# A change to a kernel

A Trainium2 kernel in raw Bass. Each change is traced through the code before it is run; then its result is given, and at the end why.

## The inputs

From the reference program:

~~~python
D_MODEL = 1024
BATCH = 1
SEQ = 128
DEPTH = 1
DEC_BATCH = 1
DEC_SEQ = 512
PAST_LEN = 256
GRID_W = 64
D_MIX = D_MODEL
D_LRU = D_MIX // 2
LRU_BLOCKS = 8
LRU_BW = D_LRU // LRU_BLOCKS
LRU_C = 8.0
CONV_W = 4
CONV_LEFT = 2
D_HGRN = D_MIX - D_LRU
HG_HEADS = 4
HG_DK = D_HGRN // HG_HEADS
HG_DV = D_HGRN // HG_HEADS
CHUNK = 16
N_EXPERTS = 16
EC_CAPACITY_FACTOR = 2
D_EXPERT = D_MODEL
N_MOD = 6
IN_SIZES = (D_LRU, D_LRU, D_HGRN, D_HGRN, D_HGRN, D_HGRN, D_HGRN)
D_IN = sum(IN_SIZES)
EPS = 1e-6
kernel_name = "hybrid_rglru_hgrn2_ec_moe_diffusion_step"
_drawn_inputs = setup_inputs
def setup_inputs(seed: int = 0) -> dict:
    key = jax.random.key(seed)
    ks = jax.random.split(key, 32)
    f32 = jnp.float32
    nrm = lambda k, shape, s: jax.random.normal(k, shape, f32) * s
    u = jax.random.uniform(ks[14], (DEPTH, 2, D_LRU), f32, minval=0.9, maxval=0.999)
    a0 = u ** (1.0 / LRU_C)
    return {
        "x_prompt": nrm(ks[0], (BATCH, SEQ, D_MODEL), 1.0),
        "x_sample": nrm(ks[1], (DEC_BATCH, DEC_SEQ, D_MODEL), 1.0),
        "state_lru": nrm(ks[2], (DEC_BATCH, DEPTH, 2, D_LRU), 0.5),
        "state_hgrn": nrm(ks[3], (DEC_BATCH, DEPTH, 2, HG_HEADS, HG_DK, HG_DV), 0.5),
        "c": nrm(ks[4], (DEC_BATCH, D_MODEL), 1.0),
        "c_ctx": nrm(ks[5], (D_MODEL,), 1.0),
        "w_ada": nrm(ks[6], (DEPTH, D_MODEL, N_MOD * D_MODEL), 0.5 * D_MODEL ** -0.5),
        "b_ada": nrm(ks[7], (DEPTH, N_MOD * D_MODEL), 0.01),
        "norm_mix": 1.0 + nrm(ks[8], (DEPTH, D_MODEL), 0.02),
        "w_in": nrm(ks[9], (DEPTH, D_MODEL, D_IN), D_MODEL ** -0.5),
        "conv_w": nrm(ks[10], (DEPTH, CONV_W, D_LRU), CONV_W ** -0.5),
        "conv_b": nrm(ks[11], (DEPTH, D_LRU), 0.01),
        "lru_wa": nrm(ks[12], (DEPTH, 2, LRU_BLOCKS, LRU_BW, LRU_BW), LRU_BW ** -0.5),
        "lru_ba": nrm(ks[13], (DEPTH, 2, D_LRU), 0.01),
        "lru_wx": nrm(ks[15], (DEPTH, 2, LRU_BLOCKS, LRU_BW, LRU_BW), LRU_BW ** -0.5),
        "lru_bx": nrm(ks[16], (DEPTH, 2, D_LRU), 0.01),
        "lru_lambda": jnp.log(a0) - jnp.log1p(-a0),
        "norm_lru": 1.0 + nrm(ks[17], (DEPTH, D_LRU), 0.02),
        "hgrn_gamma": nrm(ks[18], (2, DEPTH + 1, D_HGRN), 0.5),
        "norm_hgrn": 1.0 + nrm(ks[19], (DEPTH, HG_DV), 0.02),
        "w_out": nrm(ks[20], (DEPTH, D_MIX, D_MODEL), D_MIX ** -0.5),
        "norm_ffn": 1.0 + nrm(ks[21], (DEPTH, D_MODEL), 0.02),
        "w_router": nrm(ks[22], (DEPTH, D_MODEL, N_EXPERTS), D_MODEL ** -0.5),
        "w_gate": nrm(ks[23], (DEPTH, N_EXPERTS, D_MODEL, D_EXPERT), D_MODEL ** -0.5),
        "w_up": nrm(ks[24], (DEPTH, N_EXPERTS, D_MODEL, D_EXPERT), D_MODEL ** -0.5),
        "w_down": nrm(ks[25], (DEPTH, N_EXPERTS, D_EXPERT, D_MODEL), D_EXPERT ** -0.5),
        "norm_final": 1.0 + nrm(ks[26], (D_MODEL,), 0.02),
    }
def setup_inputs(seed=0):
    import zlib
    import numpy as np
    out = dict(_drawn_inputs(seed))
    spreads = {}
    factors = {'state_lru': 4.627,
     'state_hgrn': 8.0,
     'norm_mix': 3.513,
     'lru_ba': 8.0,
     'lru_bx': 8.0,
     'norm_lru': 8.0,
     'norm_hgrn': 8.0,
     'norm_ffn': 7.726,
     'norm_final': 2.785}
    for name, (base, spread) in spreads.items():
        noise = np.random.default_rng([zlib.crc32(name.encode()), seed]).standard_normal(out[name].shape)
        drawn = base * np.exp(spread * noise) if base else spread * noise
        out[name] = __import__('jax').numpy.asarray(drawn.astype(out[name].dtype))
    for name, factor in factors.items():
        out[name] = (out[name] * factor).astype(out[name].dtype)
    return out
~~~

## The kernel

This version passes the check below. Parts that the changes do not touch are left out, as marked.

~~~python
import numpy as np
import concourse.bass as bass
from concourse import mybir
from contextlib import ExitStack
F32 = mybir.dt.float32
I32 = mybir.dt.int32
U32 = mybir.dt.uint32
ALU = mybir.AluOpType
ACT = mybir.ActivationFunctionType
AX = mybir.AxisListType
P = 128
D = 1024
KT = D // P
TS, TP = 512, 128
T = TS + TP
NT = T // P
# ... lines 17 to 19 left out
LT = 4
# ... lines 21 to 27 left out
SLOTS = 6
# ... lines 29 to 43 left out
IN_XR, IN_GR, IN_Q, IN_FF, IN_FB, IN_V, IN_OG = range(7)
# ... lines 45 to 47 left out
SLOT_OF, TURNS = {}, [0] * SLOTS
for _what, _slot in LOADS:
    SLOT_OF[_what] = (_slot, TURNS[_slot])
# ... lines 51 to 54 left out
HEAD_TURN = {what: 0 for what in SPARE}
HEAD_USES = [0] * SLOTS
for _n, _what in enumerate(what for what in PAIR_LOADS if what not in SPARE):
    _slot = (1 + _n) % SLOTS
# ... lines 59 to 65 stand in the diff
for _h in range(1, HEADS):
    FILL += [[(IN_Q, _h), (IN_OG, _h)], [(IN_FF, _h), (IN_FB, _h), (IN_V, _h)]]
FILL += [[(IN_GR, 0), (IN_GR, 1)], [(IN_GR, 2), (IN_GR, 3)]]
HEAD0 = [(IN_Q, 0), (IN_OG, 0), (IN_FF, 0), (IN_FB, 0), (IN_V, 0)]
EARLY = FILL[1].pop(0)
USE = {item: n for n, item in enumerate(HEAD0 + [EARLY] + [item for fill in FILL for item in fill])}
# ... lines 72 to 75 left out
def program(nc, x_prompt, x_sample, state_lru, state_hgrn, c, c_ctx, w_ada, b_ada, norm_mix, w_in,
            conv_w, conv_b, lru_wa, lru_ba, lru_wx, lru_bx, lru_lambda, norm_lru, hgrn_gamma,
            norm_hgrn, w_out, norm_ffn, w_router, w_gate, w_up, w_down, norm_final,
            y_prompt, y_sample, new_state_lru, new_state_hgrn):
    h_rows = nc.dram_tensor("h_rows", [T, D], F32).ap()
# ... lines 81 to 83 left out
    with ctx:
# ... lines 85 to 87 left out
        def sem(name):
            return ctx.enter_context(nc.semaphore(name))
        ring = sb("ring", [P, SLOTS, KT, 512])
        wide = ring[:, :, :, :].rearrange("p s (k h) n -> p s k (h n)", h=2)
# ... lines 92 to 127 left out
        stat = sb("stat", [P, 4, NT])
# ... lines 129 to 138 left out
        pa = [ps("pa0"), ps("pa1")]
        p45, p67 = ps("p45"), ps("p67")
        hT = reg_a[:, :].rearrange("p (k t) -> p k t", k=KT)
        acc = reg_a[:, :].rearrange("p (i d) -> p i d", i=NT)
# ... lines 143 to 148 left out
        rg = [[reg_c[:, (4 + d) * T:(5 + d) * T] for d in range(2)], [yT[:, d, :] for d in range(2)]]
        ig = [[reg_c[:, (6 + d) * T:(7 + d) * T] for d in range(2)], [yT[:, 2 + d, :] for d in range(2)]]
# ... lines 151 to 172 left out
        h_tok = [reg_c[:, (1 - b) * D:(2 - b) * D] for b in range(2)]
# ... lines 174 to 201 left out
        def fours(x):
            h = x.shape[1] // 512
            if h == 1:
                return x.rearrange("p (q k) -> p k q", k=4)
            return x.rearrange("p (h q k) -> p h k q", h=h, k=4)
        def in_fours(x):
            h = x.shape[1] // 512
            if h == 1:
                return x.rearrange("p (k q) -> p k q", k=4)
            return x.rearrange("p (h k q) -> p h k q", h=h, k=4)
        xsT = reg_b[:, 0:KT * P].rearrange("p (k n) -> p k n", k=KT)
# ... lines 213 to 218 left out
        spare = {("g", 0, 0): [reg_d[:, 0:D], reg_d[:, D:2 * D], reg_d[:, 4 * D:5 * D], reg_c[:, 3 * D:4 * D]],
                 ("u", 1, 1): [reg_a[:, k4 * D:(k4 + 1) * D] for k4 in range(4)],
# ... lines 221 to 228 left out
        four = [pa[0], pa[1], p45, p67]
        def ada_round(at):
            return at + 1 if at < MIXED else MIXED + (at - MIXED) // 2 + 1
        def x_at(i, late):
# ... lines 233 to 239 stand in the diff
            return p67[:, 640 + P * (n - 2):640 + P * (n - 1)]
        def ada_at(at, turned):
            if at < MIXED:
                a = 512 + 256 * turned + P * (at % 2)
# ... lines 244 to 251 left out
        loaded = [sem(f"ring_loaded{s}") for s in range(SLOTS)] + [sem("spare_up_loaded")]
        spare_rows = sem("spare_gate_and_down_loaded")
        freed = [sem(f"ring_freed{s}") for s in range(SLOTS)] + [sem("spare_used")]
# ... lines 255 to 259 left out
        act_step, dve_step, pool_step = sem("act_step"), sem("dve_step"), sem("pool_step")
# ... lines 261 to 265 left out
        xr_ps, xr_in, conv_done = sem("xr_sums"), sem("conv_input"), sem("conv_done")
        gate_ps, gate_in = sem("gate_sums"), sem("gates_sigmoid")
        gates_done, a_done = sem("lru_gates"), sem("lru_decay")
# ... lines 269 to 282 left out
        hsq, hn_ps, hlog, hstd, hy = sem("head_squares"), sem("head_norm_sums"), sem("head_norm_log"), sem("head_norm_rstd"), sem("head_y_done")
        lst_ps, lst_done = sem("lru_state_turned"), sem("lru_state_row")
        s_xre, rows_in_s, g2_in = sem("x_reloaded"), sem("rows_loaded"), sem("g2_rows_loaded")
# ... lines 286 to 291 stand in the diff
        wrs_done, rb_ps, rb_done = sem("router_scaled"), sem("router_bias_sums"), sem("router_bias")
        topk_s, topk_p = sem("sample_topk_done"), sem("prompt_topk_done")
        slots_ps, rows_s_done, rows_p_done = sem("slots_ps"), sem("sample_slots_done"), sem("prompt_slots_done")
        nf_in = sem("norm_final_loaded")
        acc_store = [sem("sample_residual_stored"), sem("prompt_residual_stored")]
        g_s, g_p = sem("sample_rows_gathered"), sem("prompt_rows_gathered")
# ... lines 298 to 307 left out
        params = dict(c=c, c_ctx=c_ctx, norm_mix=norm_mix, conv_w=conv_w, conv_b=conv_b, lru_ba=lru_ba,
                      lru_bx=lru_bx, lru_lambda=lru_lambda, norm_lru=norm_lru, hgrn_gamma=hgrn_gamma,
                      norm_hgrn=norm_hgrn, norm_ffn=norm_ffn, state_lru=state_lru)
        def col(name, i=0):
            return pv[:, ROW0[name] + i:ROW0[name] + i + 1]
        def cols(name, a=0, b=None):
            n = ROWS_OF[name] if b is None else b
            return pv[:, ROW0[name] + a:ROW0[name] + n]
# ... lines 316 to 324 stand in the diff
            n = PAIR_LOADS.index((m, kh, e))
            s = (FIRST_SLOT + n) % SLOTS
            return s, TURNS[s] + HEAD_USES[s] - 2 + n // SLOTS
        def uses(i, m, kh, e, head):
            s, turn = chunk(m, kh, e, head)
            return freed[s], (2 if s == SLOTS else turn + 1) if head else i * 2 + turn + 1
        def weights(m, kh, e, k4, head):
            s, _ = chunk(m, kh, e, head)
            return wide[:, s, k4, :] if s < SLOTS else spare[(m, kh, e)][k4]
        w_in_v = w_in[0].rearrange("(k p) n -> p k n", p=P)
        w_ada_v = w_ada[0].rearrange("(k p) n -> p k n", p=P)
        w_mix_v = w_ada[0].rearrange("(k p) (g c n) -> p k g c n", p=P, c=MIXED, n=2 * P)
# ... lines 337 to 343 left out
        def _(sp_eng):
            for i in range(NT):
                src = x_sample[0, i * P:(i + 1) * P, :] if i < NT - 1 else x_prompt[0]
                sp_eng.dma_start(x_tok[:, i, :], src).then_inc(s_x[i], 16)
            def mixed(c):
                s = SLOT_OF[("ada", c)][0]
                for g in range(2):
                    sp_eng.dma_start(ring[:, s, :, 2 * P * g:2 * P * g + 2 * P], w_mix_v[:, :, g, c, :]).then_inc(loaded[s], 16)
            def first_columns(a, b, done):
                s = SLOT_OF[("in", IN_XR)][0]
                sp_eng.dma_start(ring[:, s, a:b, :], w_in_v[:, a:b, IN_XR * 512:(IN_XR + 1) * 512]).then_inc(done, 16)
# ... lines 355 to 360 left out
            for what, s in LOADS[1 + MIXED:]:
                kind, i = what
                turn = SLOT_OF[what][1]
                if turn:
                    sp_eng.wait_ge(freed[s], turn)
                src = {"ada": w_ada_v, "in": w_in_v, "out": w_out_v}[kind][:, :, i * 512:(i + 1) * 512]
                sp_eng.dma_start(ring[:, s], src).then_inc(loaded[s], 16)
            def expert_rows(i, m, kh, e):
                wsrc = {"g": w_gate, "u": w_up, "d": w_down}[m][0]
                src = wsrc[bass.ds(i * 2 + e, 1), kh * 512:(kh + 1) * 512, :]
                return src.rearrange("o (p k) n -> p (o k) n", p=P)
            def head_load(m, kh, e):
                s, turn = chunk(m, kh, e, True)
                sp_eng.wait_ge(freed[s], turn)
                sp_eng.dma_start(wide[:, s], expert_rows(0, m, kh, e)).then_inc(loaded[s], 16)
            def spare_row(what, k4, done):
                sp_eng.dma_start(spare[what][k4].unsqueeze(1), expert_rows(0, *what)[:, k4:k4 + 1, :]).then_inc(done, 16)
            head_load("g", 0, 1)
            head_load("g", 1, 0)
            head_load("g", 1, 1)
            sp_eng.wait_ge(hy, HEADS)
            for k4 in range(4):
                spare_row(("g", 0, 0), k4, spare_rows)
            head_load("u", 0, 0)
# ... lines 385 to 396 stand in the diff
            for k4 in range(4):
# ... lines 398 to 409 stand in the diff
                if k4 == 2:
                    sp_eng.wait_ge(slots_ps, 2)
                spare_row(("d", 0, 1), k4, spare_rows)
            for e in range(2):
                head_load("d", 1, e)
            with sp_eng.Fori(1, PAIRS) as i:
                for m, kh, e in PAIR_LOADS:
                    s, turn = chunk(m, kh, e)
                    sp_eng.wait_ge(freed[s], i * 2 + turn)
                    sp_eng.dma_start(wide[:, s], expert_rows(i, m, kh, e)).then_inc(loaded[s], 16)
            sp_eng.dma_start(nf_row, norm_final.partition_broadcast(P)).then_inc(nf_in, 16)
            for e in range(2):
                for kind in range(2):
                    sp_eng.wait_ge(added[e][kind], 16 * (PAIRS - 1))
            for i in range(NT):
                sp_eng.dma_start(acc[:, i, :], sum_rows[i * P:(i + 1) * P, :]).then_inc(back, 16)
            for i in range(NT):
                sp_eng.wait_ge(f_y, i + 1)
                dst = y_sample[0, i * P:(i + 1) * P, :] if i < NT - 1 else y_prompt[0]
                sp_eng.dma_start(dst, acc[:, i, :]).then_inc(y_dma, 16)
            sp_eng.wait_ge(y_dma, NT * 16)
        @block.gpsimd
        def _(pool):
            nc.gpsimd.memset(eps[:, :], EPS).then_inc(s_consts, 1)
            nc.gpsimd.memset(ident[:, :], 0.0).then_inc(pool_step, 1)
            nc.gpsimd.memset(ones[:, :], 1.0).then_inc(s_consts, 1)
            pool.wait_ge(pool_step, 1)
            nc.gpsimd.affine_select(out=ident[:, :], in_=ident[:, :], compare_op=ALU.not_equal, fill=1.0, base=0,
                                    pattern=[[-1, P]], channel_multiplier=1).then_inc(s_consts, 1)
            nc.gpsimd.memset(causal[:, :], 1).then_inc(pool_step, 1)
            pool.wait_ge(pool_step, 2)
# ... lines 441 to 448 left out
            pool.wait_ge(loaded[SLOT_OF[("ada", 2)][0]], loaded_by(SLOT_OF[("ada", 2)][0], 0))
# ... lines 450 to 458 left out
            pool.wait_ge(h_mod, MIXED)
            pool.wait_ge(xt_dve, NT + MIXED)
            nc.gpsimd.tensor_copy(hT_p[:, :, :], hT[:, :, TS:T]).then_inc(pool_step, 1)
# ... lines 462 to 484 left out
            def rows_out(i):
                pool.wait_ge(h_ready, i + 1)
                if i >= 2:
                    pool.wait_ge(h_store[i % 2], 16 * (i // 2))
                nc.gpsimd.tensor_tensor(in_fours(h_tok[i % 2]), fours(acc[:, i, :]),
                                        stat[:, 3, i:i + 1].unsqueeze(2).unsqueeze(3).to_broadcast([P, 2, 4, P]), ALU.mult).then_inc(pool_step, 1)
                pool.wait_ge(pool_step, 4 + i)
                pool.dma_start(h_rows[i * P:(i + 1) * P, :], h_tok[i % 2]).then_inc(h_store[i % 2], 16)
            for i in range(NT - 1):
                rows_out(i)
            pool.wait_ge(empty[0], N_USE // 2 + 1)
            pool.wait_ge(gr_y, LT)
            nc.gpsimd.tensor_tensor(yT[:, 0:LT, TS:T], yT[:, 0:LT, TS:T], gate_p.rearrange("p (j t) -> p j t", j=LT),
                                    ALU.mult).then_inc(gr_y, 1)
            def gather_s(i):
                pool.indirect_dma_start(xg_s, None, h_rows[0:TS, :], bass.IndirectOffsetOnAxis(row_s[:, i:i + 1], 0)).then_inc(g_s, 16)
            def gather_p(i):
                pool.indirect_dma_start(xg_p, None, h_rows, bass.IndirectOffsetOnAxis(row_p[:, i:i + 1], 0)).then_inc(g_p, 16)
            pool.wait_ge(rows_s_done, 1)
# ... lines 504 to 510 stand in the diff
            pool.wait_ge(y_ps, 2 * NT)
            pool.wait_ge(g_p, 16)
            pool.sem_inc(out_free, 1)
# ... lines 514 to 519 left out
            for i in range(PAIRS - 1):
# ... lines 521 to 543 left out
                pool.sem_inc(out_free, 1)
            pool.wait_ge(g_s, 16 * PAIRS)
# ... lines 546 to 548 left out
        def _(pe):
            def mm(out, lhsT, rhs, start=True, stop=True, **kw):
                return nc.tensor.matmul(out, lhsT, rhs, start=start, stop=stop, **kw)
            def wait_load(what):
                s, turn = SLOT_OF[what]
                pe.wait_ge(loaded[s], loaded_by(s, turn))
# ... lines 555 to 561 stand in the diff
                g, j = item
                n, s = USE[item], wait_load(("in", g))
                if ks[0] == 0:
                    wait_pa(n)
                for k in ks:
                    r = mm(pa[n % 2][:, 0:TS], ring[:, s, k, j * P:(j + 1) * P], hT[:, k, 0:TS], k == 0, k == KT - 1)
                if g == IN_GR and ks[-1] == KT - 1:
                    r.then_inc(full, 1)
            def project_prompt(item):
                g, j = item
                if g == IN_GR:
                    return
                n, s = USE[item], SLOT_OF[("in", g)][0]
                for k in range(KT):
                    r = mm(pa[n % 2][:, TS:T], ring[:, s, k, j * P:(j + 1) * P], hT[:, k, TS:T], k == 0, k == KT - 1)
                r.then_inc(full, 1)
                if j == HEADS - 1:
                    pe.wait_ge(full, n + 1)
                    pe.sem_inc(freed[s], 1)
            def project(item):
                project_sample(item)
                project_prompt(item)
            def ada_sum(at):
# ... lines 585 to 594 left out
                r.then_inc(freed[s], 1)
# ... lines 596 to 612 left out
            def xr_sample(j, m):
                s = SLOT_OF[("in", IN_XR)][0]
                pe.wait_ge(xr_first if m == 0 else loaded[s], 16)
                pe.wait_ge(h_mod, m + 1)
                if m == 0:
                    pe.wait_ge(xt_act, NT)
                    pe.wait_ge(xt_dve, NT)
                if j == LT - 1:
                    pe.wait_ge(pv_done, 2)
                for k in (2 * m, 2 * m + 1):
                    mm(four[j][:, 0:TS], ring[:, s, k, j * P:(j + 1) * P], hT[:, k, 0:TS], k == 0, k == KT - 1)
            def xr_prompt(j, ks):
                s = SLOT_OF[("in", IN_XR)][0]
                if j == LT - 1:
                    pe.wait_ge(ada_add, MIXED)
                pe.wait_ge(xt_dve, NT + ks[-1] // 2 + 1)
                for k in ks:
                    r = mm(four[j][:, TS:T], ring[:, s, k, j * P:(j + 1) * P], hT[:, k, TS:T], k == 0, k == KT - 1)
                if ks[-1] == KT - 1:
                    r.then_inc(xr_ps, 1)
                    if j == LT - 1:
                        pe.wait_ge(xr_ps, LT)
                        pe.sem_inc(freed[s], 1)
            def gates(j, d):
                n = 4 * j + 2 * d
# ... lines 638 to 648 stand in the diff
                            at, out = 64 * (hf ^ g), 64 * hf
                            r = mm(gate_at(j, d, g)[out:out + 64, a:b], wbd[at:at + 64, g, d, j, out:out + 64],
                                   (xc[j], x_swap[j % 2])[g][at:at + 64, a:b])
                r.then_inc(gate_ps, 2)
            def lru_sum():
                pe.wait_ge(lsq_done, LT + 1)
                pe.wait_ge(gate_in, 4 * LT)
                mm(p45[:, 0:TS], ones[:, :], sq[0][:, 0:TS])
                mm(p45[:, TS:T], ones[:, :], sq[0][:, TS:T]).then_inc(ln_ps, 1)
                nc.tensor.transpose(p67[0:8, 0:P], lru_last[:, :, :].rearrange("p d j -> p (d j)"), ident[:, :]).then_inc(lst_ps, 1)
            def head_norm(h):
# ... lines 660 to 662 left out
                mm(p45[:, TS:T], ones[:, :], hn[:, TS:T]).then_inc(hn_ps, 1)
# ... lines 664 to 730 left out
            def gate_prompt(a, b):
                s = SLOT_OF[("in", IN_GR)][0]
                if a == 0:
                    pe.wait_ge(pool_step, 3)
                    pe.wait_ge(y_free, 6)
# ... lines 736 to 738 left out
                if b == LT * KT:
                    r.then_inc(full, 1)
                    pe.wait_ge(full, N_USE + 1)
                    pe.sem_inc(freed[s], 1)
            def y_last(half, ks):
                s = SLOT_OF[("out", half)][0]
                for k in ks:
                    if k == LT and half == 0:
                        pe.wait_ge(empty[0], N_USE // 2 + 1)
                    elif k == 0:
                        pe.wait_ge(gr_y, LT + 1)
                    r = mm(pa[0][:, half * 512:half * 512 + 512], yT[:, k, TS:T], ring[:, s, k, :], k == LT, k == LT - 1)
                if k == LT - 1:
                    r.then_inc(y_ps, 1)
            def y_sums(i, a, b):
                m = N_USE + i
                for n in range(a, b):
                    half, at = n // KT, n % KT
                    s = SLOT_OF[("out", half)][0]
                    if at == 0:
# ... lines 759 to 761 left out
                        else:
                            pe.wait_ge(y_free, 2 * (i - 2) + half + 1)
# ... lines 764 to 768 left out
                    if at == KT - 1:
                        r.then_inc(y_ps, 1)
# ... lines 771 to 793 left out
            xr_sample(3, 0)
            ada_turn(1)
            for j in range(3):
                xr_prompt(j, (0, 1))
            xr_sample(0, 1)
            xr_sample(1, 1)
            ada_sum(2)
            xr_sample(2, 1)
            ada_turn(2)
            xr_sample(3, 1)
            for j in range(3):
                xr_prompt(j, (2, 3))
# ... lines 806 to 840 stand in the diff
                    pe.wait_ge(ln_log, 1)
                elif u in ADA_UNIT:
                    pe.wait_ge(sc_done, NSC * u)
                if u in ADA_UNIT:
                    ada_sum(ADA_UNIT[u])
                project_prompt(fill[0])
# ... lines 847 to 941 left out
            gate_prompt(17, 27)
            aff_turn(3)
            gate_prompt(27, 32)
# ... lines 945 to 950 stand in the diff
            for m, src in enumerate((idf_h[1], val_s)):
# ... lines 952 to 959 stand in the diff
                mm(slots_in_p[0:32, 0:8], idf_p[:, 16:48], ident[0:NE, 0:NE:2], True, False)
                mm(slots_in_p[0:32, 0:8], idf_p[:, 0:32], ident[0:NE, 1:NE:2], False, True)
                mm(slots_in_p[0:CP, 8:16], idf_p[:, 16:32], ident[0:NE, 1:NE:2])
# ... lines 963 to 965 left out
            def turn_rows():
                pe.wait_ge(g_s, 16)
# ... lines 968 to 974 left out
            def add_rows(i):
# ... lines 976 to 978 left out
                for half in range(2):
# ... lines 980 to 983 left out
                    else:
                        rows = slice(64 * half, 64 * half + 64)
                        r = mm(dst[:, cols], which[rows, TS:T], out_q[rows, :])
                    r.then_inc(oh_ps, 1)
            def pair(i, head, last=False):
                def use(m, kh):
                    for e in range(2):
                        s, turn = chunk(m, kh, e, head)
                        if s == SLOTS and m == "g":
                            pe.wait_ge(spare_rows, 16 * 4)
                        elif s == SLOTS and m == "u":
                            pe.wait_ge(loaded[s], 16 * 4)
# ... lines 996 to 1002 stand in the diff
                        k = 4 * kh + k4
                        for q in range(P // SW):
                            rows = slice(q * SW, (q + 1) * SW)
                            w = weights(m, kh, q * SW // CS, k4, head)[:, cols]
                            r = mm(dst[rows, cols], xT[:, k, rows], w, k == 0, k == KT - 1)
                    return r
                def prompt_sums(m, kh, xT, dst, steps=(0, 1, 2, 3)):
                    for k4 in steps:
                        k = 4 * kh + k4
                        for q in range(4):
                            half, e = q // 2, q % 2
                            s, _ = chunk(m, kh, e, head)
                            w = weights(m, kh, e, k4, head)[:, half * 512:half * 512 + 512]
                            r = mm(dst[32 * q:32 * q + CP, :], xT(k, e), w, k == 0, k == KT - 1)
                            if k4 == 3 and half == 1:
                                r.then_inc(freed[s], 1)
# ... lines 1019 to 1024 left out
                if head:
# ... lines 1026 to 1031 left out
                    sample_sums("g", 0, 0, xsT, pa[0], (3,))
                    sample_sums("g", 0, 1, xsT, pa[0], (0,))
                    aff_turn(NT - 1)
                    sample_sums("g", 0, 1, xsT, pa[0], (1, 2, 3))
                    use("g", 1)
                    sample_sums("g", 1, 0, xsT, pa[0], (0,))
                    prompt_slots()
                    sample_sums("g", 1, 0, xsT, pa[0], (1, 2, 3)).then_inc(g_ps, 1)
                    sample_sums("g", 1, 1, xsT, pa[0]).then_inc(g_ps, 1)
                    pe.wait_ge(out_done, 3)
                    use("u", 0)
# ... lines 1043 to 1052 stand in the diff
                    use("g", 0)
                    sample_sums("g", 0, 0, xsT, pa[0])
                    sample_sums("g", 0, 1, xsT, pa[0])
                    prompt_sums("g", 0, rows_p, p45[:, 0:512])
                    use("g", 1)
                    sample_sums("g", 1, 0, xsT, pa[0]).then_inc(g_ps, 1)
                    sample_sums("g", 1, 1, xsT, pa[0]).then_inc(g_ps, 1)
# ... lines 1060 to 1062 left out
                    sample_sums("u", 0, 0, xsT, pa[1])
                    sample_sums("u", 0, 1, xsT, pa[1])
                prompt_sums("u", 0, rows_p, p45[:, 512:1024])
                use("u", 1)
                sample_sums("u", 1, 0, xsT, pa[1]).then_inc(u_ps2, 1)
                sample_sums("u", 1, 1, xsT, pa[1]).then_inc(u_ps2, 1)
# ... lines 1069 to 1073 left out
                if not last:
# ... lines 1075 to 1078 left out
                    sample_sums("d", 1, 0, hsT, p67).then_inc(d_ps, 1)
                    sample_sums("d", 1, 1, hsT, p67).then_inc(d_ps, 1)
                    pe.wait_ge(ht2_done, i * 4 + 4)
                    prompt_sums("d", 1, hidden_p, p45[:, 512:1024])
                else:
# ... lines 1084 to 1087 left out
                    sample_sums("d", 1, 0, hsT, p67).then_inc(d_ps, 1)
                    sample_sums("d", 1, 1, hsT, p67).then_inc(d_ps, 1)
# ... lines 1090 to 1098 left out
            pe.wait_ge(y_ps, 2 * NT)
            pe.sem_inc(freed[SLOT_OF[("out", 1)][0]], 1)
            turn_rows()
            acc_turn(NT - 1)
            pe.wait_ge(y_free, 2 * NT)
# ... lines 1104 to 1108 left out
        def _(act):
# ... lines 1110 to 1114 left out
            def A(out, in_, f, **kw):
                return nc.scalar.activation(out, in_, f, **kw)
# ... lines 1117 to 1122 left out
            A(stat[:, 2, 0:1], eps[:, 0:1], ACT.Sqrt).then_inc(rstd_x, 1)
            for i in range(NT):
                act.wait_ge(s_x[i], 16)
                A(yT_rows[:, i, :], x_tok[:, i, :], ACT.Square, accum_out=stat[:, 0, i:i + 1]).then_inc(ss_x, 1)
# ... lines 1127 to 1129 left out
                A(stat[:, 2, i:i + 1], stat[:, 0, i:i + 1], ACT.Sqrt, bias=eps[:, 0:1], scale=1.0 / D).then_inc(rstd_x, 1)
# ... lines 1131 to 1133 left out
            def ada_copy(at):
                if at < MIXED:
                    s, turn = SLOT_OF[("ada", at)]
                    act.wait_ge(freed[s], turn + 1)
                    if at >= 2:
                        act.wait_ge(ada_ps, at - 1)
                    A(ada_sb[:, (at % 2) * P:(at % 2 + 1) * P], ada_at(at, 0), ACT.Copy).then_inc(adr_done, 1)
                    return
                for n in range(2):
                    s, turn = SLOT_OF[("ada", at + n)]
                    act.wait_ge(freed[s], turn + 1)
                act.wait_ge(ada_ps, ada_round(at) - 1)
                A(ada_sb[:, :], p45[:, P:3 * P], ACT.Copy).then_inc(adr_done, 1)
            def x_copy(i, turned):
                act.wait_ge(xt_ps, turned)
                A(hT[:, 4:KT, i * P:(i + 1) * P], x_at(i, 1).rearrange("p (k t) -> p k t", k=4), ACT.Copy).then_inc(xt_act, 1)
# ... lines 1150 to 1157 left out
            A(sp[:, 1, :], sp[:, 0, :], ACT.Exp, scale=-1.0).then_inc(sp_e, 1)
            A(lb[:, :], dgam[:, :], ACT.Sigmoid).then_inc(sp_e, 1)
            A(oml[:, :], dgam[:, :], ACT.Sigmoid, scale=-1.0).then_inc(sp_e, 1)
            ada_copy(2)
            ada_copy(3)
            def conv_input(j):
# ... lines 1164 to 1167 left out
                    act.wait_ge(conv_done, 2 * j - 3)
                ns = ROWS * (GRID_W + 3)
                A(xpad[j % 2][:, 0:ns].rearrange("p (r w) -> p r w", r=ROWS)[:, :, CONV_LEFT:CONV_LEFT + GRID_W],
                  four[j][:, 0:TS].rearrange("p (r w) -> p r w", r=ROWS), ACT.Copy)
# ... lines 1172 to 1187 stand in the diff
                    act.wait_ge(gate_in, 4 * j + 2 * d + 1)
                    A(th[b][d], rg[b][d], ACT.Tanh, scale=sp[:, 3, 4 * d + j:4 * d + j + 1]).then_inc(gates_done, 1)
            def lru_exp(j):
                b = j % 2
                act.wait_ge(gates_done, 2 * j + 2)
                for d in range(2):
                    A(rg[b][d], rg[b][d], ACT.Exp, scale=sp[:, 4, 4 * d + j:4 * d + j + 1]).then_inc(a_done, 1)
# ... lines 1195 to 1198 left out
            def lru_square(j):
                act.wait_ge(lru_done, j + 1)
                act.wait_ge(gate_ps, 4 * LT)
                A(sq[j], xc[j], ACT.Square).then_inc(lsq_done, 1)
            def projected(item):
                g, h = item
                n = USE[item]
                act.wait_ge(full, n + 1)
                src, e = pa[n % 2][:, 0:T], empty[n % 2]
                if g == IN_OG:
                    A(yT[:, LT + h, :], src, ACT.Silu).then_inc(e, 1)
                elif g == IN_GR:
                    A(raw[0][h][:, 0:TS], src[:, 0:TS], ACT.Gelu_apprx_tanh).then_inc(e, 1)
# ... lines 1212 to 1235 stand in the diff
            act.wait_ge(conv_done, LT + 2)
            projected(EARLY)
            act.wait_ge(ln_ps, 1)
            A(a2[0], p45[:, 0:T], ACT.Ln, bias=eps[:, 0:1], scale=1.0 / (LT * P)).then_inc(ln_log, 1)
            act.wait_ge(ln_log, 1)
            A(a2[0], a2[0], ACT.Exp, scale=-0.5).then_inc(ln_rstd, 1)
# ... lines 1242 to 1244 left out
            def head_log(h):
                act.wait_ge(hn_ps, h + 1)
                A(hn[:, :], p45[:, 0:T], ACT.Ln, bias=eps[:, 0:1], scale=1.0 / DK).then_inc(hlog, 1)
            def head_rstd(h):
                act.wait_ge(hlog, h + 1)
                A(hn[:, :], hn[:, :], ACT.Exp, scale=-0.5).then_inc(hstd, 1)
            def v_copy(u):
                act.wait_ge(vt_ps, u + 1)
                A(v_tok, p67[:, 0:T], ACT.Copy).then_inc(vt_done, 1)
            for u in range(UNITS):
                h, d = u // 2, u % 2
                rw, fill = raw[h % 2], FILL[u]
# ... lines 1257 to 1272 left out
                A(lf, W[6], ACT.Ln, bias=lb[:, 4 * d + h:4 * d + h + 1], scale=oml[:, 4 * d + h:4 * d + h + 1]).then_inc(lfk, 1)
# ... lines 1274 to 1287 left out
                A(W[6], W[6], ACT.Exp, scale=-1.0).then_inc(exp_done, 1)
# ... lines 1289 to 1308 left out
                A(k_tok, p67[:, 0:512], ACT.Copy).then_inc(kt_done, 1)
# ... lines 1310 to 1312 left out
            act.wait_ge(pool_step, 3)
            act.dma_start(acc[:, 0:NT - 1, :], x_sample[0].rearrange("(i p) d -> p i d", p=P)).then_inc(s_xre, 16)
            act.dma_start(acc[:, NT - 1, :], x_prompt[0]).then_inc(s_xre, 16)
# ... lines 1316 to 1318 left out
            def rows_in():
                act.wait_ge(xs_ps, 1)
                for k in range(KT // 2, KT):
                    r = A(xsT[:, k, :], p67[:, k * P:(k + 1) * P], ACT.Identity, bias=x_mod[:, 1, 0, k:k + 1],
                          scale=x_mod[:, 0, 0, k:k + 1])
                r.then_inc(xs_done, 1)
            for i in range(NT):
                for half in range(2):
# ... lines 1327 to 1331 left out
                    r = A(dump[half], acc[:, i, half * 512:half * 512 + 512], ACT.Square, accum_out=ss_h[:, half, i:i + 1])
                r.then_inc(ss2, 1)
                act.dma_start(sum_rows[i * P:(i + 1) * P, :], acc[:, i, :]).then_inc(acc_store[int(i == NT - 1)], 16)
                if i == NT - 2:
                    act.wait_ge(ht_ps, i + 1)
                    act.wait_ge(lg_ps, i - 1)
# ... lines 1338 to 1343 stand in the diff
                    if i >= 2:
                        act.wait_ge(lg_ps, i - 1)
                    A(accT[i % 2], p45[:, :], ACT.Copy).then_inc(ht_done, 1)
                act.wait_ge(mx_done, i + 1)
                A(aff[:, i % 2, :], z_rt[:, i % 2, :], ACT.Exp, bias=sm[:, i % 2, 0:1],
                  accum_out=sm[:, i % 2, 1:2]).then_inc(ex_done, 1)
                if i == NT - 2:
                    act.wait_ge(full, N_USE + 1)
                    A(gate_p, pa[0][:, 0:LT * P], ACT.Gelu_apprx_tanh).then_inc(empty[0], 1)
            def hidden(i, head=False):
                for half in range(2):
                    act.wait_ge(g_ps, i * 2 + half + 1)
                    cols_ = slice(half * 512, half * 512 + 512)
                    A(in_fours(hid_s[:, cols_]), fours(pa[0][:, cols_]), ACT.Silu).then_inc(silu_done, 1)
                act.wait_ge(*uses(i, "g", 1, 1, head))
                A(in_fours(hid_p), fours(p45[:, 0:512]), ACT.Silu).then_inc(silu_done, 1)
            def next_rows(i, head=False):
                act.wait_ge(*uses(i - 1, "u", 1, 1, head))
# ... lines 1362 to 1365 left out
                for k in range(KT):
                    r = A(xpT[:, k, :, :].rearrange("p e n -> p (e n)"), x_raw[:, k, P:P + 32], ACT.Identity,
                          bias=x_mod[:, 1, 1, k:k + 1], scale=x_mod[:, 0, 1, k:k + 1])
# ... lines 1369 to 1376 left out
            for i in range(NT):
# ... lines 1378 to 1380 left out
                A(sq_out[i % 2], acc[:, i, :], ACT.Square, accum_out=stat[:, 0, i:i + 1]).then_inc(f_ss, 1)
                act.wait_ge(f_ss, i + 1)
                A(stat[:, 2, i:i + 1], stat[:, 0, i:i + 1], ACT.Sqrt, bias=eps[:, 0:1], scale=1.0 / D).then_inc(f_std, 1)
        @block.vector
        def _(dve):
# ... lines 1386 to 1397 left out
            def x_rows(i):
                dve.wait_ge(rstd_x, i + 2)
                chain(V.reciprocal(stat[:, 3, i:i + 1], stat[:, 2, i:i + 1]))
                V.tensor_scalar(x_tok[:, i, :], x_tok[:, i, :], stat[:, 3, i:i + 1], None, ALU.mult).then_inc(x_norm, 1)
# ... lines 1402 to 1480 left out
            def conv(j):
                dve.wait_ge(xr_in, j + 1)
# ... lines 1483 to 1500 left out
            def swap_halves(j):
                dve.wait_ge(conv_done, 2 * j + 1)
                if j >= 2:
                    dve.wait_ge(gate_ps, 4 * j - 4)
# ... lines 1505 to 1513 left out
            def lru_in(j):
                b = j % 2
                if j == 0:
                    dve.wait_ge(conv_done, LT + 2)
                for d in range(2):
                    dve.wait_ge(gate_in, 4 * j + 2 * d + 2)
# ... lines 1520 to 1569 left out
            def head_out(h):
# ... lines 1571 to 1574 left out
                V.tensor_tensor(yT[:, LT + h, :], yT[:, LT + h, :], o_sum[:, :], ALU.mult).then_inc(hy, 1)
            def gate_sample(j):
                m = USE[(IN_GR, j)]
                dve.wait_ge(empty[m % 2], m // 2 + 1)
                V.tensor_tensor(yT[:, j, 0:TS], yT[:, j, 0:TS], raw[0][j][:, 0:TS], ALU.mult).then_inc(gr_y, 1)
            for u in range(UNITS):
# ... lines 1581 to 1663 left out
                else:
                    dve.wait_ge(o_done, u)
                    V.tensor_tensor(o_sum[:, 0:TS], o_sum[:, 0:TS], p67[:, 0:TS][:, ::-1], ALU.add)
                    V.tensor_tensor(o_sum[:, TS:T], o_sum[:, TS:T], p67[:, TS:T][:, ::-1], ALU.add).then_inc(o_done, 1)
# ... lines 1668 to 1670 left out
            def residual(i, half):
                m, g, cols_ = N_USE + i, int(i == NT - 1), slice(half * 512, half * 512 + 512)
                dve.wait_ge(y_ps, 2 * i + half + 1)
# ... lines 1674 to 1676 left out
                V.tensor_tensor(y_tmp[:, cols_], pa[m % 2][:, cols_], g1r[g][:, cols_], ALU.mult).then_inc(y_free, 1)
                dve.wait_ge(y_free, 2 * i + half + 1)
                V.tensor_tensor(acc[:, i, cols_], acc[:, i, cols_], y_tmp[:, cols_], ALU.add).then_inc(acc_done, 1)
# ... lines 1680 to 1684 left out
            def norm_sum(i):
                dve.wait_ge(ss2, i + 1)
                V.tensor_tensor(stat[:, 1, i:i + 1], ss_h[:, 0, i:i + 1], ss_h[:, 1, i:i + 1], ALU.add).then_inc(h_sc, 1)
            def norm_rstd(i):
                dve.wait_ge(h_std, i + 1)
                V.reciprocal(stat[:, 3, i:i + 1], stat[:, 2, i:i + 1]).then_inc(h_ready, 1)
# ... lines 1691 to 1695 left out
            def softmax(i):
                g = int(i == NT - 1)
                dve.wait_ge(lg_ps, i + 1)
                dve.wait_ge(h_ready, i + 1)
# ... lines 1700 to 1787 left out
            V.tensor_scalar(idf_p[:, 16:32], idf_p[:, 16:32], float(TS), None, ALU.add).then_inc(topk_p, 1)
# ... lines 1789 to 1792 left out
            dve.sem_inc(out_done, 3)
# ... lines 1794 to 1805 left out
            def next_rows(i):
                dve.wait_ge(xp_done, i)
                dve.wait_ge(g_s, i * 16 + 16)
# ... lines 1809 to 1812 left out
            def hidden(i, head=False):
# ... lines 1814 to 1831 left out
                dve.wait_ge(*uses(i, "u", 1, 1, head))
                V.tensor_tensor(in_fours(hid_p), in_fours(hid_p), fours(p45[:, 512:1024]), ALU.mult).then_inc(hid_done, 1)
# ... lines 1834 to 1931 left out
~~~

## The check

Each version is built for the chip and then run in the instruction-level simulator with its race detector on. The run must end, and the outputs must be finite and agree with the reference within bounds. A version can fail by a data race, a semaphore race, a deadlock, NaN or inf, wrong values, a read of memory that it has not written, or a refusal by the build. The simulator fills memory that was never written with NaN and refuses most reads of bytes that still belong to an earlier tile.

## Change 1, to the kernel above

~~~diff
--- before.py
+++ after.py
@@ -59,7 +59,7 @@
     HEAD_SLOT[_what], HEAD_TURN[_what] = _slot, TURNS[_slot] + HEAD_USES[_slot]
     HEAD_USES[_slot] += 1
 FIRST_SLOT = (1 + len(PAIR_LOADS) - len(SPARE)) % SLOTS
-HALVES = ("u", 0, 1)
+HALVES, QUARTERS = ("u", 0, 1), ("u", 1, 0)
 SW = 32
 MIXED = 4
 FILL = []
@@ -233,7 +233,7 @@
             n = i if not late else (i - 1) % 6
             return four[n // 2][:, 512 * (n % 2):512 * (n % 2) + 512]
         def gate_at(j, d, g):
-            return four[g if (j, d) == (0, 1) else 2 + g]
+            return four[g if j < 2 and d == 0 else 2 + g]
         def score_at(n):
             if n < 2:
                 return p45[:, 512 * n:512 * n + P]
@@ -286,6 +286,7 @@
         y_ps, y_free = sem("y_sums"), sem("y_taken")
         acc_done, ss2, h_sc, h_std = sem("residual_done"), sem("ffn_squares"), sem("ffn_var"), sem("ffn_std")
         h_ready = sem("ffn_rstd")
+        h_last = sem("prompt_rows_normed")
         h_store = [sem("h_stored0"), sem("h_stored1")]
         ht_ps, ht_done, lg_ps, mx_done, ex_done, aff_done, at_ps, at_done = (sem(x) for x in (
             "h_turned", "hT_ready", "logits_ps", "max_done", "exp_done", "aff_done", "aff_turned", "affT_ready"))
@@ -316,9 +317,12 @@
         def flat(ap):
             names = "abcdef"[:len(ap.shape)]
             return ap.rearrange(f"{' '.join(names)} -> ({' '.join(names)})") if len(names) > 1 else ap
-        def loaded_by(s, turn):
-            split = chunk(*HALVES, True)
-            return 16 * (turn + 1 + (s < MIXED) + (s == split[0] and turn >= split[1]))
+        def loaded_by(s, turn, later=False):
+            more = 0
+            for what, pieces in ((HALVES, 2), (QUARTERS, 4)):
+                at = chunk(*what, True)
+                more += (pieces - 1) * (s == at[0] and (later or turn >= at[1]))
+            return 16 * (turn + 1 + (s < MIXED) + more)
         def chunk(m, kh, e, head=False):
             if head:
                 return HEAD_SLOT[(m, kh, e)], HEAD_TURN[(m, kh, e)]
@@ -385,12 +389,13 @@
             s, turn = chunk(*HALVES, True)
             sp_eng.wait_ge(freed[s], turn)
             sp_eng.dma_start(wide[:, s, 0:2], expert_rows(0, *HALVES)[:, 0:2, :]).then_inc(loaded[s], 16)
-            sp_eng.wait_ge(g_s, 16)
+            sp_eng.wait_ge(y_free, 2 * NT - 1)
             sp_eng.dma_start(wide[:, s, 2:4], expert_rows(0, *HALVES)[:, 2:4, :]).then_inc(loaded[s], 16)
             sp_eng.wait_ge(y_ps, 2 * NT)
             sp_eng.wait_ge(pool_step, NT + 2)
             sp_eng.wait_ge(ss2, NT - 1)
             sp_eng.wait_ge(acc_store[0], 16 * (NT - 1))
+            sp_eng.wait_ge(g_s, 16)
             for k4 in range(4):
                 spare_row(("u", 1, 1), k4, loaded[SLOTS])
             sp_eng.wait_ge(spare_rows, 16 * 4)
@@ -398,12 +403,15 @@
                 if k4 == 2:
                     sp_eng.wait_ge(acc_done, 2 * NT)
                 if k4 == 3:
-                    sp_eng.wait_ge(pool_step, NT + 3)
+                    sp_eng.wait_ge(h_last, 1)
                     sp_eng.wait_ge(ss2, NT)
                     sp_eng.wait_ge(acc_store[1], 16)
                     sp_eng.wait_ge(ht_ps, NT)
                 spare_row(("d", 0, 0), k4, spare_rows)
-            head_load("u", 1, 0)
+            s, turn = chunk(*QUARTERS, True)
+            sp_eng.wait_ge(freed[s], turn)
+            for k4 in range(4):
+                sp_eng.dma_start(wide[:, s, k4:k4 + 1], expert_rows(0, *QUARTERS)[:, k4:k4 + 1, :]).then_inc(loaded[s], 16)
             for k4 in range(4):
                 if k4 == 1:
                     sp_eng.wait_ge(lg_ps, NT)
@@ -504,7 +512,8 @@
             pool.wait_ge(h_store[0], 16 * 2)
             pool.wait_ge(h_store[1], 16 * 2)
             gather_s(0)
-            rows_out(NT - 1)
+            pool.wait_ge(h_last, 1)
+            pool.dma_start(h_rows[TS:T, :], h_tok[0]).then_inc(h_store[0], 16)
             pool.wait_ge(rows_p_done, 1)
             pool.wait_ge(h_store[0], 16 * 3)
             gather_p(0)
@@ -555,7 +564,7 @@
                 return s
             def wait_pa(n):
                 if n < 2:
-                    pe.wait_ge(gate_in, 3 + n)
+                    pe.wait_ge(gate_in, 5 + n)
                 else:
                     pe.wait_ge(empty[n % 2], n // 2)
             def project_sample(item, ks=range(KT)):
@@ -638,11 +647,11 @@
                 pe.wait_ge(conv_done, (2, 4, 7, 8)[j])
                 if n == 0:
                     pe.wait_ge(s_wbd, 16 * 9)
-                    pe.wait_ge(xr_in, LT)
+                    pe.wait_ge(xr_in, 2)
                 elif n == 2:
                     pe.wait_ge(xr_in, LT)
                 else:
-                    pe.wait_ge(gate_in, n if n > 4 else 2)
+                    pe.wait_ge(gate_in, n if n > 6 else n - 2)
                 for a, b in ((0, TS), (TS, T)):
                     for hf in range(2):
                         for g in range(2):
@@ -806,35 +815,36 @@
             ada_sum(3)
             xr_sample(0, 2)
             ada_turn(3)
+            xr_sample(1, 2)
             xr_sample(0, 3)
             xr_prompt(0, range(4, KT))
-            for j in range(1, LT):
+            xr_sample(1, 3)
+            xr_prompt(1, range(4, KT))
+            for j in range(2, LT):
                 xr_sample(j, 2)
                 xr_sample(j, 3)
                 xr_prompt(j, range(4, KT) if j < LT - 1 else range(KT))
             gates(0, 0)
             gates(0, 1)
             gates(1, 0)
-            project_sample(HEAD0[0], range(0, 4))
             gates(1, 1)
-            project_sample(HEAD0[0], range(4, KT))
-            project_prompt(HEAD0[0])
+            project(HEAD0[0])
             project(HEAD0[1])
             gates(2, 0)
-            project_sample(HEAD0[2])
+            project_sample(HEAD0[2], range(0, 6))
             gates(2, 1)
+            project_sample(HEAD0[2], range(6, KT))
+            gates(3, 0)
             project_prompt(HEAD0[2])
-            gates(3, 0)
-            project_sample(HEAD0[3], range(0, 4))
             gates(3, 1)
-            project_sample(HEAD0[3], range(4, KT))
-            project_prompt(HEAD0[3])
+            project(HEAD0[3])
             project(HEAD0[4])
             project(EARLY)
+            project_sample(FILL[0][0], range(0, 2))
             lru_sum()
             for u in range(UNITS):
                 fill = FILL[u]
-                project_sample(fill[0])
+                project_sample(fill[0], range(2 if u == 0 else 0, KT))
                 if u >= 2 and u % 2 == 0:
                     head_norm(u // 2 - 1)
                 if u == 0:
@@ -945,6 +955,8 @@
             y_last(1, (4, 5, 6, 7))
             y_last(0, (4, 5, 6, 7))
             y_last(0, (0, 1, 2, 3))
+            pe.wait_ge(y_ps, 2 * NT - 1)
+            pe.sem_inc(freed[SLOT_OF[("out", 0)][0]], 1)
             mm(p45[:, 0:512], ident[:, :], reg_b[:, 0:512])
             pe.wait_ge(topk_s, 1)
             pe.wait_ge(y_free, 2 * (NT - 1))
@@ -952,8 +964,6 @@
                 for odd in range(2):
                     mm(slots_in_s[64 * odd:64 * odd + 64, 8 * m:8 * m + 8], src, ident[0:NE, odd:NE:2])
             mm(slots_in_s[0:CS, 16:24], idf_h[1], ident[0:NE, 1:NE:2]).then_inc(slots_ps, 1)
-            pe.wait_ge(y_ps, 2 * NT - 1)
-            pe.sem_inc(freed[SLOT_OF[("out", 0)][0]], 1)
             y_last(1, (0, 1, 2, 3))
             def prompt_slots():
                 pe.wait_ge(topk_p, 1)
@@ -996,7 +1006,7 @@
                         elif s == SLOTS:
                             pe.wait_ge(spare_rows, 16 * 12)
                         else:
-                            pe.wait_ge(loaded[s], loaded_by(s, turn) if head else i * 32 + loaded_by(s, turn))
+                            pe.wait_ge(loaded[s], loaded_by(s, turn) if head else i * 32 + loaded_by(s, turn, True))
                 def sample_sums(m, kh, half, xT, dst, steps=(0, 1, 2, 3)):
                     cols = slice(half * 512, half * 512 + 512)
                     for k4 in steps:
@@ -1043,10 +1053,11 @@
                     sample_sums("u", 0, 0, xsT, pa[1])
                     pe.wait_ge(g_p, 16)
                     turn_prompt_rows()
-                    sample_sums("u", 0, 1, xsT, pa[1])
+                    sample_sums("u", 0, 1, xsT, pa[1], (0, 1))
                     pe.wait_ge(xp_done, 1)
                     prompt_sums("g", 0, rows_p, p45[:, 0:512])
                     prompt_sums("g", 1, rows_p, p45[:, 0:512])
+                    sample_sums("u", 0, 1, xsT, pa[1], (2, 3))
                 else:
                     pe.wait_ge(xs_done, i * 2 + 2)
                     pe.wait_ge(xp_done, i + 1)
@@ -1172,16 +1183,17 @@
                 A(xpad[j % 2][:, ns + CONV_LEFT:ns + CONV_LEFT + TP], four[j][:, TS:T], ACT.Copy).then_inc(xr_in, 1)
             for j in range(LT):
                 conv_input(j)
-            def lru_gates(j):
+            def lru_gates(j, d):
                 b = j % 2
-                if j >= 2:
+                if j >= 2 and d == 0:
                     act.wait_ge(lru_done, j - 1)
-                for d in range(2):
-                    for g in range(2):
-                        n = 4 * j + 2 * d + g
-                        act.wait_ge(gate_ps, n + 1)
-                        A((rg, ig)[g][b][d], gate_at(j, d, g)[:, 0:T], ACT.Sigmoid,
-                          bias=col(("lru_ba", "lru_bx")[g], 4 * d + j)).then_inc(gate_in, 1)
+                for g in range(2):
+                    n = 4 * j + 2 * d + g
+                    act.wait_ge(gate_ps, n + 1)
+                    A((rg, ig)[g][b][d], gate_at(j, d, g)[:, 0:T], ACT.Sigmoid,
+                      bias=col(("lru_ba", "lru_bx")[g], 4 * d + j)).then_inc(gate_in, 1)
+            def lru_tanh(j):
+                b = j % 2
                 if j == 0:
                     act.wait_ge(sp_done, 1)
                 for d in range(2):
@@ -1212,24 +1224,31 @@
                 else:
                     m = {IN_Q: 2, IN_FF: 0, IN_FB: 1, IN_V: 3}[g]
                     A(raw[h % 2][m], src, ACT.Silu if g == IN_Q else ACT.Copy).then_inc(e, 1)
-            lru_gates(0)
-            lru_gates(1)
+            for j in range(2):
+                for d in range(2):
+                    lru_gates(j, d)
+            lru_tanh(0)
+            lru_tanh(1)
             lru_exp(0)
             lru_exp(1)
             projected(HEAD0[0])
             lru_root(0)
             lru_root(1)
             projected(HEAD0[1])
-            lru_gates(2)
-            lru_gates(3)
+            lru_gates(2, 0)
+            lru_gates(2, 1)
+            lru_tanh(2)
+            lru_gates(3, 0)
+            projected(HEAD0[2])
+            lru_gates(3, 1)
+            lru_tanh(3)
             lru_exp(2)
             lru_exp(3)
-            projected(HEAD0[2])
-            lru_square(0)
-            lru_square(1)
             lru_root(2)
             lru_root(3)
             projected(HEAD0[3])
+            lru_square(0)
+            lru_square(1)
             lru_square(2)
             projected(HEAD0[4])
             lru_square(3)
@@ -1338,6 +1357,10 @@
                     A(accT[i % 2][:, 512:D], p45[:, 512:D], ACT.Copy).then_inc(ht_done, 1)
                 act.wait_ge(h_sc, i + 1)
                 A(stat[:, 2, i:i + 1], stat[:, 1, i:i + 1], ACT.Sqrt, bias=eps[:, 0:1], scale=1.0 / D).then_inc(h_std, 1)
+                if i == NT - 1:
+                    act.wait_ge(h_ready, NT)
+                    act.wait_ge(h_store[0], 16 * 2)
+                    A(in_fours(h_tok[0]), fours(acc[:, i, :]), ACT.Copy, scale=stat[:, 3, i:i + 1]).then_inc(h_last, 1)
                 A(sp[:, 4, 1:2], eps[:, 0:1], ACT.Exp)
                 if i < NT - 2:
                     act.wait_ge(ht_ps, i + 1)
~~~

### Trace

1. Hunks in order.
 - `QUARTERS = ("u", 1, 0)` is named.
 - `gate_at` puts j<2, d=0 in pa0/pa1 and the rest in p45/p67.
 - Semaphore `h_last` is added.
 - `loaded_by` counts extra pieces and takes `later`.
 - SP: the second half of HALVES waits on `y_free` 9, `g_s` moves down, `pool_step` NT+3 becomes `h_last`, and u10 loads as four DMAs.
 - Pool: `rows_out(NT - 1)` becomes a wait on `h_last` plus a DMA.
 - PE: `wait_pa` 5+n; gate waits; xr and projection order; the out-0 free moves up; `later=True`; u half 1 splits around the prompt sums.
 - ACT: gates and tanh are separated, calls are reordered, and the prompt rows' normalisation is added.

2. Gate banks. `gates` runs n=0,2,...,14.
 - n=0 writes pa0/pa1, last read by `conv_input(0)` and `conv_input(1)`; `xr_in` 2 covers both.
 - n=2 writes p45/p67, read by `conv_input(2)` and `(3)`; `xr_in` LT covers them.
 - n=4 returns to pa and waits `gate_in` 2, the two Sigmoids of n=0,1.
 - n=6 returns to p45/p67 and waits `gate_in` 4.
 - n=8 (j=2, d=0) writes p45/p67 and waits 8, which includes the reads of (1,1).
 - n=10,12,14 wait their own n.
 ACT issues (0,0),(0,1),(1,0),(1,1),(2,0),(2,1),(3,0),(3,1), so `gate_in` rises in n order. Every bank is drained before it is rewritten.

3. Can the first projections hit pa while gate (1,0) is being read? `pe.wait_ge(gate_in, 5 + n)`: pa0 is read by n=4, which gives 5; pa1 by n=5, which gives 6. PE issues HEAD0[0] after `gates(1, 1)`. The Trainium skill's PSUM page makes two engines in one bank and quadrant an error, so exactness matters here, and 5 and 6 are exact.

4. xr reorder. `xr_sample(1, 2)` waits `h_mod` 3 after `ada_turn(3)` is already issued. Group (j=1) still starts with k=0 and ends with k=7; its prompt columns lie in the second bank of the tile. `r.then_inc(xr_ps, 1)` fires once per j, and j=3 still ends the sequence and frees the slot.

5. Deadlock between PE and ACT.
 - After HEAD0[0] and HEAD0[1], `gates(2, 0)` needs `gate_in` 8, which ACT gives before any tanh.
 - HEAD0[2] needs `empty[0]` 1, from `projected(HEAD0[0])`.
 - `gates(2, 1)` needs 10 from `lru_gates(2, 0)`, which waits `lru_done` 1; exp and root for j=0 come before it on ACT.
 - `gates(3, 0)` needs 12.
 - `project_prompt(HEAD0[2])` raises `full` to 3 before `gates(3, 1)`, which needs 14.
 - ACT does `lru_gates(3, 0)` (14), `projected(HEAD0[2])` (`full` 3), then `lru_gates(3, 1)`.
 - HEAD0[3] needs `empty[1]` 1, HEAD0[4] `empty[0]` 2, EARLY `empty[1]` 2. FILL[0][0], n=6, needs `empty[0]` 3 from `projected(HEAD0[4])`, which ACT reaches without `lru_sum`.
 No cycle shows in the printed lines.

6. Split projections. `project_sample(FILL[0][0], range(0, 2))` waits once (`ks[0] == 0`); the u=0 continuation starts at k=2 with no second start flag. `lru_sum` writes p45/p67 meanwhile, different banks from pa0. HEAD0[2] in (0..5) and (6,7) is likewise one group with only p45/p67 written between.

7. ACT order. `lru_tanh` waits `gate_in` 4j+2d+1 and `sp_done` for j=0; `lru_exp` waits `gates_done` 2j+2. Overwriting rg/ig for j=2,3 stays behind `lru_done` j-1 at d=0, and d=1 follows on the same queue after that wait.
 `projected(HEAD0[2])` now writes `raw[0][0]` before the last gate matmuls are known done. Whether `raw` shares bytes with `x_swap` is in left-out lines. The squares 0 and 1 move behind `lru_root(3)`; whether DVE wants `lsq_done` before its third scan is left out too. Neither can be settled from what is printed.

8. `loaded_by`. The head's non-spare loads in order are g01,g10,g11,u00,u01,u10,d10,d11 on slots 1,2,3,4,5,0,1,2, taking natural PAIR_LOADS order. HALVES is slot 5, QUARTERS slot 0, each with HEAD_USES 1.
 - Slot 0 in the head: TURNS+1 mixed piece, plus four DMAs, is TURNS+5 units; the formula gives TURNS+1+1+3.
 - Slot 0, pair 1, first trip: TURNS+6 units. `i * 32` gives 2, turn+1 is TURNS, mixed 1, pieces 3: TURNS+6.
 - Slot 5, pair 1: TURNS+2+1; formula 2+TURNS+1.
 The non-head turn there is TURNS-1, below the head turn, so `later` is what supplies the extra. Second uses add one on both sides, and each later pair adds 2 units, as 32 does.

9. SP waits. Slot 5 is already free when its second half waits `y_free` 9, so `g_s` there guarded no slot byte. `g_s` 16 still precedes the u11 spare rows. `y_free` 9 comes from DVE's `residual(4, 0)` after PE's ninth `y_ps`, which needs no load that SP issues later. The four quarters wait `freed[s]` once, then each writes its own k4.

10. `h_last`. ACT waits `h_ready` NT and `h_store[0]` 32, so rows 0 and 2 have left `h_tok[0]` and the reciprocal in `stat[:, 3, 4]` is done. `h_ready` 5 needs `h_std` 5, issued just above on ACT; DVE's `softmax(4)` also waits `h_ready` 5, so ACT's next wait, `mx_done` 5, already needed it. Both operands are [P,2,4,128] views in SBUF, and the scale is a [P,1] pointer, which the skill's ScalarE page allows. Pool waits `h_last`, stores rows 512 to 639, and `gather_p` waits `h_store[0]` 48.

11. `pool_step` counts: three early, then four rows give 7 = NT+2, still met. The old 8 is replaced by `h_last` before spare row 3. Later `pool_step` waits, if any, are left out.

12. Remaining PE edits. `y_ps` 9 follows `y_last(0, (0, 1, 2, 3))`, so freeing slot out-0 there is complete. u half 1 in steps (0,1) then (2,3) keeps one start at k=0, and slots of u00/u01 are freed only by the later `prompt_sums("u", 0, ...)`. The g prompt sums use p45, not pa1.

13. Every printed wait matches its count. The riskiest new access is gate (1,0) and HEAD0[0] sharing pa, closed by `pe.wait_ge(gate_in, 5 + n)`; next is `h_tok[0]` on ACT, closed by `act.wait_ge(h_store[0], 16 * 2)`. The residual risk is the unseen placement of `raw` and the DVE order in step 7. The forecast is a pass.

Verdict before the run: it passes the check (chance of passing: 76 in 100).

### Result

The version passed the check. It also gave the right result on a Trainium2 chip.

## Why change 1 passed

A near version failed with a data race:

~~~text
RaceCondition: Single-core race (core 0)
READ(ring) without proper synchronization with prior op WRITE(ring) that updates ring_loaded5 to 80, but this READ only waited on ring_loaded5 >= 64. The prior op is SDMA packets on HWDGE queue of SP (qSPDynamicHW) engines 0,1,2,3,4,5,6,7,8,9,10,11,12,13,14,15 (#61 on engine 0).
Prior Instruction I-177 :  SP DMACopy out=[dt.float32@ring_set+20480:[[24576, 128], [1, 4096]], R64[SP_bcreg0_lo:SP_bcreg0_hi]] in=[dt.float32@in_w_gate_dram_set:R[SP_tmp_175][[4096, 128], [1, 4096]], R64[SP_bcreg0_lo:SP_bcreg0_hi]] queue=qSPDynamicHW mode=Copy oob_is_err=True cce_op=AluOpType.bypass single_packet=False ant_dge_precooked=True  update:S[ring_loaded5]+=16
[cut]
~~~

From that version to this one:

~~~diff
--- before.py
+++ after.py
@@ -318,9 +318,9 @@
             names = "abcdef"[:len(ap.shape)]
             return ap.rearrange(f"{' '.join(names)} -> ({' '.join(names)})") if len(names) > 1 else ap
-        def loaded_by(s, turn):
+        def loaded_by(s, turn, later=False):
             more = 0
             for what, pieces in ((HALVES, 2), (QUARTERS, 4)):
                 at = chunk(*what, True)
-                more += (pieces - 1) * (s == at[0] and turn >= at[1])
+                more += (pieces - 1) * (s == at[0] and (later or turn >= at[1]))
             return 16 * (turn + 1 + (s < MIXED) + more)
         def chunk(m, kh, e, head=False):
@@ -1007,5 +1007,5 @@
                             pe.wait_ge(spare_rows, 16 * 12)
                         else:
-                            pe.wait_ge(loaded[s], loaded_by(s, turn) if head else i * 32 + loaded_by(s, turn))
+                            pe.wait_ge(loaded[s], loaded_by(s, turn) if head else i * 32 + loaded_by(s, turn, True))
                 def sample_sums(m, kh, half, xT, dst, steps=(0, 1, 2, 3)):
                     cols = slice(half * 512, half * 512 + 512)
~~~

The easiest place to break is the count on a ring slot when the pair loop reuses it. For slot 5 the head loads `HALVES` in two pieces. At pair 1 the non-head turn is TURNS-1, below the head's TURNS, so `turn >= at[1]` is false and only `later` adds the extra piece.

The near version lacks `later`. Its wait is 32+16*TURNS; the message's 64 gives TURNS 2. Two loads, two pieces and the gate load make 80, the message's other number. The two loads and the two pieces already reach 64, so PE could read before the named `w_gate` copy at `ring_set+20480` (5*4096) landed. The code gives the counts; the message gives the race.

The kernel before the change has the same slot 5 shortfall. What likely protected it is `use("g", 1)`, which also waits on slot 0, whose count was exact. The gate load there is issued after slot 5's on SP, and the Trainium skill's DMA page says each engine's increment lands after its earlier writes; both loads spray over 16 engines. `QUARTERS` then made slot 0 short by three units too (TURNS+3 against TURNS+6), a value the head alone passes, so that cover went. `loaded_by(s, turn, True)` restores both counts.

The trace in hindsight. The forecast was right. Step 8 decided it: it recounted slot 0 as TURNS+6 and slot 5 as TURNS+3 on both sides, and said that `later` supplies the extra piece because the non-head turn is TURNS-1. The message's 64 and 80 confirm the slot 5 count with TURNS 2. 

Step 7 left two doubts on unprinted lines: whether `raw` shares bytes with `x_swap`, and the DVE order around `lsq_done`. The pass reports no race or hang from either in the simulator, and the chip gave the right result; the layout itself stays unprinted. Step 8's slot order also rests on `PAIR_LOADS`, which is left out, though the printed head loads and the message's slot fit it.

To carry over. When a load is cut into more pieces that each increment its semaphore, recount every later wait on that slot, including loop waits whose turn number is below the split's turn. A short wait may have been covered only by an exact wait on a neighbouring slot's later load, so check that the change leaves that neighbour exact.
